# Two-layer trunk: gated linear recurrence, then chunked gated delta rule

A Trainium2 kernel in Tile, and a series of changes to it. Each change is traced through the code, then its result is given.

The kernel runs two layers over 2048 tokens of width 1024, in units of 1024 tokens that are handled as 512-token groups and 128-token chunks. Python generators emit the instructions: `Weave` orders the generators by modelled engine times, by `Slots` tokens that stand for tile buffers, and by `Event` objects, and Tile adds the semaphores. Projections run on the PE as three products of split `F32R` halves into PSUM, whose tiles have the tags `mm`, `tp`, `c` and `d`, two buffers each. In layer two `decay_thread` forms running sums of the log decays, `key_thread` turns them into the decay matrix `ec`, and `inverses_thread`, `levels_thread` and `recurrence_thread` apply the chunked delta rule with one state per head. Vector and scalar instructions evacuate the PSUM tiles, Pool instructions help to combine the results, and DMAs on the SP queue move intermediates through DRAM tiles.

## The inputs

The reference program's inputs, by name, type and shape:

~~~text
x: float32 [1, 2048, 1024]
c: float32 [1, 1024]
ada_w: float32 [2, 1024, 3072]
ada_b: float32 [2, 3072]
norm_g: float32 [2, 1024]
final_g: float32 [1024]
lru_in_w: float32 [1, 1024, 2048]
lru_conv_w: float32 [1, 4, 1024]
lru_conv_b: float32 [1, 1024]
lru_gate_w: float32 [1, 2, 8, 128, 128]
lru_gate_b: float32 [1, 2, 1024]
lru_lambda: float32 [1, 1024]
lru_out_w: float32 [1, 1024, 1024]
gdn_in_w: float32 [1, 1024, 4112]
gdn_conv_w: float32 [1, 4, 3072]
gdn_a_log: float32 [1, 8]
gdn_dt_bias: float32 [1, 8]
gdn_onorm_g: float32 [1, 128]
gdn_out_w: float32 [1, 1024, 1024]
~~~

## The kernel

This version passes the check below. Parts that the changes do not touch are left out, as marked.

~~~python
from contextlib import ExitStack
import concourse.bass as bass
import concourse.tile as tile
from concourse import mybir
from concourse._compat import with_exitstack
from concourse.masks import make_identity
F32 = mybir.dt.float32
F32R = mybir.dt.float32r
BF16 = mybir.dt.bfloat16
AF = mybir.ActivationFunctionType
ALU = mybir.AluOpType
S = 2048
D = 1024
P = 128
KT = D // P
T = 1024
NU = S // T
TC = 512
NTC = T // TC
TB = TC // P
NB = T // P
NH = 8
ZS = ((1, 1, 1, 1, 1, 0, 0, 3), (1, 1, 1, 1, 1, 0, 0, 3))
AHEAD = 8
POOLED = ""
KINDS = "kvq"
TP = 5
TURN = 2
BLK = 2
KTN, QTN = 6, 5
EPS = 1e-6
# ... lines 32 to 35 left out
    def __init__(self, n):
        self.n, self.taken, self.freed = n, 0, {}
class Hold:
    def __init__(self, weave, slots, token, n):
        self.weave, self.slots, self.token, self.n = weave, slots, token, n
    def done(self):
        self.n -= 1
        if self.n == 0:
            self.weave.put(self.slots, self.token)
class Thread:
    def __init__(self, gen, prio, t):
        self.gen, self.prio, self.t, self.want = gen, prio, t, None
class Weave:
    SEEN = 0.92
    LAG = {"pe": 0.2, "act": 0.3, "dve": 0.3, "pool": 0.2}
    def __init__(self):
        self.free = dict.fromkeys(("pe", "act", "dve", "pool", "sp", "dma"), 0.0)
        self.threads = []
        self.now = 0.0
    def spawn(self, gen, prio, delay=0.0):
        th = Thread(gen, prio, self.now + delay)
        self.threads.append(th)
        self.advance(th, None)
    def advance(self, th, value):
        self.now = th.t
        try:
            th.want = th.gen.send(value)
        except StopIteration:
            self.threads.remove(th)
    def put(self, slots, token):
        slots.freed[token] = self.now
    def set(self, event, value=True):
        event.t, event.value = self.now, value
    def start(self, th):
        w = th.want
        if isinstance(w, Event):
            return None if w.t is None else max(th.t, w.t)
        if isinstance(w, Slots):
            last = w.taken - w.n
            if last < 0:
                return th.t
            return max(th.t, w.freed[last]) if last in w.freed else None
        return max(th.t, self.free.get(w[0], 0.0))
# ... lines 79 to 104 left out
def trunk_kernel(ctx, tc, x, c, ada_w, ada_b, ada_c, norm_c, final_g, w1, cw1, cb1, gate_w, gate_b, lam, ow1,
# ... lines 106 to 108 left out
    PSUM = bass.MemoryType.PSUM
    dram = ctx.enter_context(tc.tile_pool(name="dram", bufs=1, space=bass.MemoryType.DRAM))
    cp = ctx.enter_context(tc.tile_pool(name="cp", bufs=1))
    hp = ctx.enter_context(tc.tile_pool(name="hp", bufs=1))
    xp = ctx.enter_context(tc.tile_pool(name="xp", bufs=2))
    ps = ctx.enter_context(tc.tile_pool(name="ps", bufs=2, space=PSUM))
    pools = {}
    y_d = dram.tile([D, S], F32, name="y_d")
    x1_d = dram.tile([S, D], F32, name="x1_d")
    z_d = dram.tile([D, S], F32, name="z_d")
    o_d = dram.tile([S // P, P, KT, 4, 32], F32, name="o_d")
    gate_d = dram.tile([1, D], F32, name="gate_d")
    def f(ap):
        return ap.bitcast(F32)
    def flat(ap):
        return ap.rearrange("p a b -> p (a b)")
    ident = cp.tile([P, P], F32, name="ident")
    make_identity(nc, ident)
    ones = cp.tile([P, P], F32, name="ones")
    pool.memset(ones, 1.0)
    mhalf = cp.tile([P, 16], F32, name="mhalf")
    pool.memset(mhalf, -0.5)
    upper = cp.tile([P, P], F32, name="upper")
    pool.memset(upper, 1.0)
    pool.affine_select(out=upper, in_=upper, compare_op=ALU.is_ge, fill=0.0, base=0,
                       pattern=[[1, P]], channel_multiplier=-1)
    middle = cp.tile([P, P], F32, name="middle")
    pool.tensor_copy(out=middle, in_=upper)
    pool.tensor_scalar(middle[0:64, :], middle[0:64, :], -1.0, 0.0, ALU.add, ALU.add)
    fold = cp.tile([32, 32], F32, name="fold")
    pool.memset(fold, 0.0)
    pool.tensor_tensor(fold[:, 0:16], ident[0:32, 0:16], ident[0:32, 16:32], ALU.add)
    c_col = cp.tile([P, KT], F32, name="c_col")
    cond = cp.tile([P, 2, 2, KT], F32, name="cond")
    sp2 = cp.tile([P, KT], F32, name="sp2")
    sp4n = cp.tile([P, KT], F32, name="sp4n")
    aexp = cp.tile([P, NH], F32, name="aexp")
    cw1_s = cp.tile([P, KT, 4], F32, name="cw1_s")
    cb1_s = cp.tile([P, KT], F32, name="cb1_s")
    gb_s = cp.tile([P, 2, KT], F32, name="gb_s")
    cw2_s = cp.tile([P, 24, 4], F32, name="cw2_s")
    onorm_s = cp.tile([P, 1], F32, name="onorm_s")
    dtb_s = cp.tile([P, NH], F32, name="dtb_s")
    carry1 = cp.tile([P, KT, 4], F32, name="carry1")
    hcar = cp.tile([P, KT], F32, name="hcar")
    carry2 = cp.tile([P, 24, 4], F32, name="carry2")
    states = [cp.tile([P, P], F32, name=f"state{h}") for h in range(NH)]
    tags = {"hf": ("xp", 2), "b4": ("xp", 4), "tt": ("xp", 2), "raw": ("xp", 2), "whi": ("xp", 2), "wlo": ("xp", 2),
            "ss": ("xp", 4), "rs": ("xp", 4)}
    tags |= {f"tf{n}": ("l1", 1) for n in range(6)}
    tags |= {t: ("ps", 2) for t in ("mm", "tp", "c", "d")}
    tags |= {t: ("l1", n) for t, n in {"xe1": 2, "xf1": 2, "tg": 4, "th": 2, "tz": 2, "gw": 1, "gh": 1, "gl": 1, "ada": 1, "ng": 1}.items()}
    tags |= {"yf": ("o1", 1), "yh": ("o1", 2), "yl": ("o1", 2), "xr": ("o1", 2), "g1": ("o1", 1)}
    tags |= {t: ("l2", n) for t, n in {
        "xe": 2, "xf": 2, "kt": KTN, "qt": QTN, "vt": 1, "ec": 3, "gr": 1, "ac": 4, "atn": 4, "kd": 4, "vn": 4,
        "rq": 4, "nk": 4, "oo": 2, "tblk": 1, "ttmp": 1, "tf": 2, "zt": 2, "t2": 2, "yt": 2, "so": 2, "ro": 2,
        "ssk": 2, "ssq": 2, "rk": 2, "cc": 2, "junk": 1, "ab": 1, "gin": 1, "gg": 1, "spe": 1, "spd": 1, "beta": 2,
        "gs": 2, "eg": 2}.items()}
    for t in ("xe", "xf", "vt", "ec", "gr", "ab", "gin", "gg", "spe", "spd"):
        tags[t] = ("l2a", tags[t][1])
    tags |= {"g2": ("o2a", 1), "fg": ("o2a", 1), "xta": ("o2a", 2)}
    tags |= {"oh": ("o2", 3), "ol": ("o2", 3), "xt": ("o2", 4), "ot": ("o2", 2)}
    slots = {t: Slots(n) for t, (_, n) in tags.items()}
    slots["turn"] = Slots(TURN)
    pools.update(xp=xp, ps=ps)
    phase, early = ExitStack(), ExitStack()
    def enter(*names):
        for name in names:
            if name.endswith("a"):
                pools[name] = early.enter_context(tc.tile_pool(name=name, bufs=1, side="right"))
            else:
                pools[name] = phase.enter_context(tc.tile_pool(name=name, bufs=1))
    def tile_(shape, tag, name, dtype=F32):
        p, n = tags[tag]
        return pools[p].tile(shape, dtype, tag=tag, name=name, bufs=n)
    w = Weave()
    events = {}
    def ev(*key):
        return events.setdefault(key, Event())
    def put(tag, token):
        w.put(slots[tag], token)
    STT, EV, CP, TR, MM, M4 = 0.665, 0.605, 0.48, 0.109, 0.2163, 0.218
    KB = 1024
    def rsqrt(out, ssq, mul, n):
        pool.tensor_scalar(ssq, ssq, mul, EPS, ALU.mult, ALU.add)
        pool.tensor_tensor(out, ssq, mhalf[:, 0:n], ALU.pow)
    def softplus(out, src, e, d):
        m = out
        dve.tensor_scalar(m, src, 0.0, None, ALU.min)
        dve.scalar_tensor_tensor(m, m, 2.0, src, ALU.mult, ALU.subtract)
        act.activation(e, m, AF.Exp)
        dve.tensor_scalar(d, e, 2.0, None, ALU.add)
        dve.reciprocal(out=d, in_=d)
        dve.tensor_tensor(e, e, d, ALU.mult)
        dve.tensor_tensor(d, e, e, ALU.mult)
        dve.tensor_scalar(m, d, 2.0 / 17.0, 2.0 / 15.0, ALU.mult, ALU.add)
        for q in (13, 11, 9, 7, 5, 3, 1):
            dve.tensor_tensor(m, m, d, ALU.mult)
            dve.tensor_scalar(m, m, 2.0 / q, None, ALU.add)
        dve.tensor_tensor(m, m, e, ALU.mult)
        dve.scalar_tensor_tensor(out, src, 0.0, m, ALU.max, ALU.add)
    def finish_columns(layer, part, d, src):
        sl = slice(4 * d, 4 * d + 4)
        cl = cond[:, layer, part, sl]
        yield "dve", 0.08, 0.13
        dve.tensor_tensor(cl, src, ada_s[:, layer, part, sl], ALU.add)
        if part == 1:
            yield "dve", 0.08
            dve.scalar_tensor_tensor(cl, cl, 1.0, norm_s[:, layer, sl], ALU.add, ALU.mult)
        w.set(ev("cond", layer, part, d))
    def columns_of(acc, pt):
        for q in range(4):
            pe.matmul(pt[:, q:q + 1], lhsT=acc[:, q * P:(q + 1) * P], rhs=ones[:, 0:1], start=True, stop=True)
    FIRST = ((1, 0), (0, 0), (1, 1), (0, 1))
    def first_loads_thread():
        yield ev("small")
        for n, (part, d) in enumerate(FIRST):
# ... lines 226 to 228 left out
            raw = p.tile([P, KT, TC], F32, tag=f"h{'hl'[n % 2]}{'BC'[n // 2]}", name=f"ada{n}")
# ... lines 230 to 234 left out
            w.set(ev("adaissue", n))
    def arrive_thread(event, value=True):
        yield "none", w.free["dma"] + w.SEEN - w.now
        w.set(event, value)
# ... lines 239 to 255 left out
    def first_pe_thread():
        c_bc, ttok = yield ev("cbc")
        for n in (0, 2):
            raw = yield ev("adaraw", n)
            ctok = yield slots["c"]
            pt = ps.tile([P, TC], F32, tag="c", name="adaps")
# ... lines 262 to 277 left out
    def first_dve_thread():
        yield ev("c")
        for n in (1, 3):
# ... lines 281 to 292 left out
            pt = ps.tile([P, 4], F32, tag="c", name="adac")
# ... lines 294 to 323 left out
    def row_halves_thread(parts):
        row = tile_([P, D], "g1", "gate0")
        yield ev("gw", 0, 2)
        for layer, part, d in parts:
# ... lines 328 to 344 left out
            pt = ps.tile([P, TC], F32, tag="tp", name="adapt")
# ... lines 346 to 388 left out
    def half_tiles(key, slot):
        p = pools["hc"] if slot == "C" else hp
        hh, hl = (p.tile([P, KT, TC], F32R, tag=f"h{q}{slot}", name=f"h{q}_{key[0]}") for q in "hl")
        w.set(ev("tiles", key), (hh, hl))
        return hh, hl
    def norm_thread(key, layer, src, t0, slot, before, after, xtags=("b4",) * TB, htag="hf"):
# ... lines 395 to 410 left out
        for k in range(KT):
# ... lines 412 to 414 left out
            pt = ps.tile([P, TC], F32, tag=bank, name="tph")
# ... lines 416 to 422 left out
    def turn_thread(key, t_d, xt, tok, ttok, b):
        yield from scale_thread(xt, ev("scaled", key, b))
        for d in range(2):
            htok = yield slots["hf"]
            yield "dve", EV
            tb = tile_([P, KT * 2, 32], "hf", "xb")
            dve.transpose(out=tb, in_=xt[:, d * TC:(d + 1) * TC].rearrange("p (a j) -> p a j", j=32))
            if d == 1:
                put("b4", tok)
            dst = t_d[4 * d:4 * d + 4, :, b * P:(b + 1) * P].rearrange("k (r i) (c j) -> c i (k r) j", i=32, j=32)
            for c_ in range(4):
                yield "sp", 64 * KB, c_ == 3
                sp.dma_start(out=dst[c_], in_=tb[32 * c_:32 * c_ + 32])
            put("hf", htok)
        put("turn", ttok)
        w.set(ev("turned", key, b))
    def turned_thread(key, layer, src, t0, slot, before, between, after):
        for e in before:
            yield e
        t_d = dram.tile([KT, P, TC], F32, tag="xt_d", name="xt_d", bufs=2)
# ... lines 443 to 455 left out
        for e in after:
            yield e
        hh, hl = half_tiles(key, slot)
        for k in range(KT):
            xk, hold = yield ev("xk", key, k // 2)
            w.spawn(split_thread(layer, xk[:, k % 2, :], hold.done, hh, hl, k, ev("split", key, k), "hf"), 1)
    def reload_thread(key, t_d):
        for k in range(KT // 2):
            tok = yield slots["b4"]
            yield "sp", 512 * KB, False
            xk = tile_([P, 2, TC], "b4", "xk")
            sp.dma_start(out=xk, in_=t_d[2 * k:2 * k + 2].rearrange("k p t -> p k t"))
            w.spawn(arrive_thread(ev("xk", key, k), (xk, Hold(w, slots["b4"], tok, 2))), 0)
        w.set(ev("loaded", key))
    def later(gen):
        yield "none", w.free["dma"] + w.SEEN - w.now
        yield from gen
    def split_thread(layer, pt, release_, hh, hl, k, done, tag):
        for part in (1, 0):
            yield ev("cond", layer, part, k // 4)
        ttok = yield slots[tag]
        yield "act", 0.665
        h = tile_([P, TC], tag, "h")
        act.activation(h, pt, AF.Identity, bias=cond[:, layer, 0, k:k + 1], scale=cond[:, layer, 1, k:k + 1])
        release_()
        early = tag == "tg" and k < KT // 2
        if early:
            yield "act", CP
            act.copy(hh[:, k, :], h)
        else:
            yield "dve", 0.33
            dve.tensor_copy(out=hh[:, k, :], in_=h)
        if early or k % 2 and tag == "hf":
            yield "pool", 1.2
            pool.tensor_tensor(hl[:, k, :], h, f(hh[:, k, :]), ALU.subtract)
        else:
            yield "dve", EV
            dve.tensor_tensor(hl[:, k, :], h, f(hh[:, k, :]), ALU.subtract)
        put(tag, ttok)
        w.set(done)
    def pair(a, b):
        return [(p, i) for i in range(NTC) for p in (a, b)]
    plans = []
# ... lines 499 to 503 left out
    for u in range(NU):
        panels = []
        for h in range(NH):
            panels += [(2, kind, h) for kind in KINDS]
            panels += [(2, "z", sum(ZS[u][:h]) + n) for n in range(ZS[u][h])]
# ... lines 509 to 511 left out
    def panel_load(name, p):
        layer, kind, h = p
        n = ("xz" if layer == 1 else "qkvz").index(kind) * KT + h
        rtok = yield slots["raw"]
        yield "sp", 512 * KB, False
        raw = tile_([P, KT, P], "raw", f"raw{n}")
        sp.dma_start(out=raw, in_=(w1 if layer == 1 else w2)[n])
        w.spawn(arrive_thread(ev("raw", name, p)), 0)
        return raw, rtok
    def panels_thread():
        yield ev("adaissue", 2)
        ahead = []
        for name, panels, _ in plans:
            for m, p in enumerate(panels):
# ... lines 526 to 536 left out
                htok = yield slots["whi"]
                ltok = yield slots["wlo"]
                if not ahead:
                    ahead.append((yield from panel_load(name, p)))
# ... lines 541 to 549 left out
                hi = tile_([P, KT, P], "whi", "whi", F32R)
                act.copy(hi, raw)
                if name[1] > 0:
                    put("raw", rtok)
                    yield ev("lo", name, p)
                else:
                    yield "pool", 2.3
                    pool.tensor_tensor(lo, raw, f(hi), ALU.subtract)
                    put("raw", rtok)
                    w.spawn(keep_thread(p, lo), 5)
                w.set(ev("w", name, p), (hi, lo, htok, ltok))
    def keep_thread(p, lo):
        kept = dram.tile([P, KT, P], F32, name=f"wlo_d{p[0]}{p[1]}{p[2]}")
        yield "sp", 512 * KB
        sp.dma_start(out=kept, in_=f(lo))
        w.set(ev("kept", p), kept)
    def products(pt, lhs, rhs, wait=None, dur=MM):
        for k in range(KT):
            if wait is not None:
                yield wait(k)
            for n, (a, b) in enumerate(((0, 0), (0, 1), (1, 0))):
                yield "pe", dur, 0.0
                pe.matmul(pt, lhsT=lhs[a][:, k, :], rhs=rhs[b][:, k, :], start=(k == 0 and n == 0),
                          stop=(k == KT - 1 and n == 2))
    def job(name, jobs, n):
        u = name[1]
        p, i = jobs[n]
        layer, kind, m = p
        hi, lo, htok, ltok = yield ev("w", name, p)
        h = yield ev("tiles", (name, i))
        rtok = None
        if layer == 2 and kind in "kq":
            rtok = yield slots[kind + "t"]
        mtok = yield slots["mm"]
        pt = ps.tile([P, TC], F32, tag="mm", name="mm")
        yield from products(pt, (hi, lo), h, (lambda k: ev("split", (name, i), k)))
        if all(q != p for q, _ in jobs[n + 1:]):
            put("whi", htok)
            put("wlo", ltok)
        if layer == 1:
            w.spawn((conv1_thread if kind == "x" else z1_thread)(u, m, i, pt, mtok), 2, 0.2)
        elif kind == "z":
            w.spawn(zgate_thread(u, m, i, pt, mtok), 6, 0.2)
        else:
            w.spawn(conv2_thread(u, kind, m, i, pt, mtok, rtok), 5, 0.2)
        if all(j != i for _, j in jobs[n + 1:]):
            w.set(ev("free", name, i))
        w.set(ev("job", name, n))
    def project_thread():
# ... lines 599 to 610 left out
        yield from out2_jobs()
    def taps(xe, xf, wc, j0=1):
        for j in range(j0, 4):
            yield "dve", STT, 0.13 if j < 3 else 0.27
            dve.scalar_tensor_tensor(xf, xe[:, 1 + j:1 + j + TC], wc[:, j:j + 1], xf, ALU.mult, ALU.add)
    def extend(xe, pt, mtok, carry, key, g):
        if g == 0:
            yield "pool", 0.1
            pool.memset(xe[:, 0:4], 0.0)
        else:
            yield ev("carry", key, g - 1)
            yield "pool", 0.14
            pool.tensor_copy(out=xe[:, 0:4], in_=carry)
        yield "act", CP
        act.copy(xe[:, 4:4 + TC], pt)
        put("mm", mtok)
# ... lines 627 to 629 left out
    def conv1_thread(u, n, i, pt, mtok):
        etok = yield slots["xe1"]
        xe = tile_([P, TC + 4], "xe1", "xe1")
        yield ev("columns")
        yield from extend(xe, pt, mtok, carry1[:, n, :], ("x", n), u * NTC + i)
        ftok = yield slots["xf1"]
        yield "pool", 0.76
        xf = tile_([P, TC], "xf1", "xf1")
        pool.tensor_scalar(xf, xe[:, 1:1 + TC], cw1_s[:, n, 0:1], cb1_s[:, n:n + 1], ALU.mult, ALU.add)
        yield from taps(xe, xf, cw1_s[:, n, :])
        put("xe1", etok)
        w.set(ev("xf", u, n, i), (xf, ftok))
    def z1_thread(u, n, i, pt, mtok):
        ztok = yield slots["tz"]
        yield "act", CP
        tz = tile_([P, TC], "tz", "tz")
        act.activation(tz, pt, AF.Tanh, scale=0.5)
        yield "dve", EV
        dve.scalar_tensor_tensor(tz, tz, 1.0, pt, ALU.add, ALU.mult)
        put("mm", mtok)
        w.set(ev("tz", u, n, i), (tz, ztok))
    def gates_thread(u, n, i):
# ... lines 652 to 663 left out
        for g in range(2):
            ctok = yield slots["c"]
            yield "pe", 3 * MM
            pg = ps.tile([P, TC], F32, tag="c", name="pg")
# ... lines 668 to 713 left out
    def gate_thread(u, n, i, g, pg, ctok):
        tok = yield slots["tg"]
        yield "act", 0.6
        tg = tile_([P, TC], "tg", "tg")
        act.activation(tg, pg, AF.Tanh, bias=gb_s[:, g, n:n + 1], scale=0.5)
        put("c", ctok)
        w.set(ev("gate1", u, n, i, g), (tg, tok))
# ... lines 721 to 743 left out
    def out_weights_thread(key, src, d, scale, slot, before, after):
# ... lines 745 to 747 left out
        hi, lo = (p.tile([P, KT, TC], F32R, tag=f"h{q}{slot}", name=f"o{q}_{key}") for q in "hl")
# ... lines 749 to 758 left out
        w.set(ev("owt", key, d), (hi, lo))
    def out_split_thread(key, d, k, raw, rtok, scale, hi, lo, after):
        for e in after:
            yield e
        yield "act", 0.95
        act.activation(hi[:, k:k + 2, :], raw, AF.Copy, scale=scale)
        yield "dve", 1.2
        dve.scalar_tensor_tensor(lo[:, k:k + 2, :], raw, scale, f(hi[:, k:k + 2, :]), ALU.mult, ALU.subtract)
        put("raw", rtok)
        w.set(ev("ow", key, d, k))
# ... lines 769 to 787 left out
    def out1_jobs():
        nb = S // P
        jobs = [(b + q, d) for b in range(0, nb, 2) for d in range(2) for q in range(2)]
        for b, d in jobs:
# ... lines 792 to 794 left out
            pt = ps.tile([P, TC], F32, tag="mm", name="mmo")
# ... lines 796 to 802 left out
    def residual1_thread(b, d, pt, mtok):
        xr, xtok = yield ev("xr", b, d)
        row = yield ev("gate", 0, d)
        yield "dve", EV
        dve.tensor_tensor(pt, pt, row[:, d * TC:(d + 1) * TC], ALU.mult)
        yield "dve", EV
        dve.tensor_tensor(xr, pt, xr, ALU.add)
        put("mm", mtok)
        yield "sp", 256 * KB
        sp.dma_start(out=x1_d[b * P:(b + 1) * P, d * TC:(d + 1) * TC], in_=xr)
        put("xr", xtok)
        w.set(ev("x1", b, d))
    def xr_thread():
        yield ev("lasthalves")
        nb = S // P
        for b, d in [(b + q, d) for b in range(0, nb, 2) for d in range(2) for q in range(2)]:
            xtok = yield slots["xr"]
            yield "sp", 256 * KB
            xr = tile_([P, TC], "xr", "xr")
            sp.dma_start(out=xr, in_=x[b * P:(b + 1) * P, d * TC:(d + 1) * TC])
            w.set(ev("xr", b, d), (xr, xtok))
    def phase1_end_thread():
        for b in range(S // P):
            for d in range(2):
                yield ev("x1", b, d)
        phase.close()
        enter("l2", "l2a")
        w.set(ev("l2"))
# ... lines 831 to 860 left out
    def zgate_thread(u, h, i, pt, mtok):
        ttok = yield slots["tt"]
        yield "act", CP
        tz = tile_([P, TC], "tt", "tz")
        act.activation(tz, pt, AF.Tanh, scale=0.5)
        yield "dve", EV
        dve.scalar_tensor_tensor(tz, tz, 1.0, pt, ALU.add, ALU.mult)
        put("mm", mtok)
        yield "sp", 256 * KB
        sp.dma_start(out=z_d[h * P:(h + 1) * P, u * T + i * TC:u * T + (i + 1) * TC], in_=tz)
        put("tt", ttok)
        w.set(ev("zd", u, h, i))
    def decay_thread(u):
# ... lines 874 to 882 left out
        yield "dve", 0.2
        dve.tensor_tensor(whl[:, :, 16:32], wraw, f(whl[:, :, 0:16]), ALU.subtract)
        put("tt", ttok)
        ab = tile_([P, NB, 16], "ab", "ab")
        for i in range(NTC):
            hpr = yield ev("tiles", (("in2", u), i))
# ... lines 889 to 891 left out
            pab = ps.tile([32, TC], F32, tag="c", name="pab")
            for k in range(KT):
                for q in range(2):
                    yield "pe", MM, 0.0
                    pe.matmul(pab, lhsT=whl[:, k, :], rhs=hpr[q][:, k, :],
                              start=(k == 0 and q == 0), stop=(k == KT - 1 and q == 1))
            ttok = yield slots["tt"]
            yield "act", CP
            abt = tile_([32, TC], "tt", "abt")
            act.copy(abt, pab)
            put("c", mtok)
            ptok = yield slots["tp"]
            yield "pe", 0.78
            pb = ps.tile([P, TB, 32], F32, tag="tp", name="pb")
            for b in range(TB):
                pe.matmul(pb[:, b, :], lhsT=abt[:, b * P:(b + 1) * P], rhs=fold, start=True, stop=True)
            put("tt", ttok)
            yield "act", 0.2
            act.copy(ab[:, i * TB:(i + 1) * TB, :], pb[:, :, 0:16])
            put("tp", ptok)
        put("tf", ftok)
        yield "act", 0.2
        beta = tile_([P, NB, NH], "beta", "beta")
        act.activation(beta, ab[:, :, 8:16], AF.Tanh, scale=0.5)
        yield "dve", 0.2
        dve.tensor_scalar(beta, beta, 0.5, 0.5, ALU.mult, ALU.add)
        gin = tile_([P, NB, NH], "gin", "gin")
        gg = tile_([P, NB, NH], "gg", "gg")
        yield "dve", 6.8
        dve.tensor_tensor(gin, ab[:, :, 0:8], dtb_s.unsqueeze(1).to_broadcast([P, NB, NH]), ALU.add)
        softplus(flat(gg), flat(gin), tile_([P, NB * NH], "spe", "sp_e"), tile_([P, NB * NH], "spd", "sp_d"))
        dve.tensor_tensor(gg, gg, aexp.unsqueeze(1).to_broadcast([P, NB, NH]), ALU.mult)
        ptok = yield slots["tp"]
        yield "pe", 1.1
        pgc = ps.tile([P, 3, NB * NH], F32, tag="tp", name="pgc")
        pe.matmul(pgc[:, 0, :], lhsT=upper, rhs=flat(gg), start=True, stop=True)
        pe.matmul(pgc[:, 1, :], lhsT=ones, rhs=flat(gg), start=True, stop=True)
        pe.matmul(pgc[:, 2, :], lhsT=middle, rhs=flat(gg), start=True, stop=True)
        yield "act", 0.3
        eg = tile_([P, 2, NB, NH], "eg", "eg")
        act.activation(eg.rearrange("p a b c -> p a (b c)"), pgc[:, 0:2, :], AF.Exp)
        yield "act", 0.3
        gc = tile_([P, NH, NB], "gs", "gc")
        act.copy(gc.rearrange("p h m -> p m h"), pgc[:, 2, :].rearrange("p (m h) -> p m h", h=NH))
        put("tp", ptok)
        ptok = yield slots["tp"]
        yield "pe", 0.2
        pgr = ps.tile([NH * NB, P], F32, tag="tp", name="pgr")
        pe.transpose(out=pgr, in_=flat(gc), identity=ident)
        yield "act", 0.3
        gr = tile_([NH * NB, P], "gr", "gr")
        act.copy(gr, pgr)
        put("tp", ptok)
        yield "act", 0.2
        act.activation(flat(gc), flat(gc), AF.Copy, scale=-1.0)
        g_d = dram.tile([NH, NB * P], F32, tag="g_d", name="g_d", bufs=2)
        yield "sp", 32 * KB
        sp.dma_start(out=g_d.rearrange("h (m t) -> (h m) t", t=P), in_=gr)
        w.set(ev("grows", u), g_d)
        w.set(ev("dec", u), (beta, gc, eg))
    def key_thread(u, h, i):
        beta, gc, eg = yield ev("dec", u)
        g_d = yield ev("grows", u)
        etok = yield slots["ec"]
        yield "sp", 256 * KB
        ec = tile_([P, TB, P], "ec", "ec")
        sp.dma_start(out=ec, in_=g_d[h:h + 1, i * TC:(i + 1) * TC].to_broadcast([P, TC]))
        yield "pool", 0.7
        pool.affine_select(out=ec, in_=ec, compare_op=ALU.is_ge, fill=-1e30, base=0, pattern=[[0, TB], [1, P]],
                           channel_multiplier=-1)
        for b in range(TB):
            yield "act", 0.295, 0.0 if b < TB - 1 else 0.3
            act.activation(ec[:, b, :], ec[:, b, :], AF.Exp, bias=gc[:, h, i * TB + b:i * TB + b + 1])
        kt, ktok = yield ev("k", u, h, i)
        ptok = yield slots["tp"]
        yield "pe", 4 * TR
        pk = ps.tile([P, TB, P], F32, tag="tp", name="pk")
        for b in range(TB):
            pe.transpose(out=pk[:, b, :], in_=kt[:, b * P:(b + 1) * P], identity=ident)
        dtok = yield slots["kd"]
        yield "act", CP
        kd = tile_([P, TB, P], "kd", "kd")
        act.copy(kd, pk)
        put("tp", ptok)
        stok = yield slots["ssk"]
        ss = tile_([P, TB], "ssk", "ssk")
        for b in range(TB):
            yield "act", 0.295, 0.0
            junk = tile_([P, P], "junk", "junk", BF16)
            act.activation(junk, kd[:, b, :], AF.Square, accum_out=ss[:, b:b + 1])
        rtok = yield slots["rk"]
        ctok = yield slots["cc"]
        ntok = yield slots["nk"]
        yield "pool", 1.5
        rr = tile_([P, TB], "rk", "rk")
        cc = tile_([P, TB], "cc", "cc")
        nk = tile_([P, TB], "nk", "nk")
        pool.tensor_copy(out=nk, in_=ss)
        rsqrt(rr, ss, 1.0, TB)
        put("ssk", stok)
        yield "pool", 0.5
        pool.tensor_tensor(cc, rr, rr, ALU.mult)
        pool.tensor_tensor(cc, cc, beta[:, i * TB:(i + 1) * TB, h], ALU.mult)
        for b in range(TB):
            yield "dve", 0.14, 0.0
            dve.tensor_scalar(ec[:, b, :], ec[:, b, :], cc[:, b:b + 1], None, ALU.mult)
        put("cc", ctok)
        ptok = yield slots["tp"]
        pkk = ps.tile([P, TB, P], F32, tag="tp", name="pkk")
        for b in range(TB):
            yield "pe", M4, 0.0
            kc = kt[:, b * P:(b + 1) * P]
            pe.matmul(pkk[:, b, :], lhsT=kc, rhs=kc, start=True, stop=True)
        atok = yield slots["ac"]
        yield "dve", EV
        ac = tile_([P, TB, P], "ac", "ac")
        dve.tensor_tensor(ac, pkk, ec, ALU.mult)
        put("tp", ptok)
        if i == 0:
            blk_d = dram.tile([NB * 4, 32, 32], F32, tag="blk_d", name="blk_d", bufs=2)
# ... lines 1012 to 1014 left out
        for b in range(4):
            yield "sp", 16 * KB, b == 3
            q0 = b * NB + i * TB
            sp.dma_start(out=blk_d[q0:q0 + TB].rearrange("c j i -> j c i"),
                         in_=ac[32 * b:32 * b + 32, :, 32 * b:32 * b + 32])
        w.set(ev("blk", u, h, i))
        for b in range(TB):
            yield "act", 0.295, 0.0
            act.activation(kd[:, b, :], kd[:, b, :], AF.Copy, scale=ec[:, b, P - 1:P])
        yield "pool", 0.16
        pool.tensor_tensor(nk, nk, rr, ALU.mult)
        put("rk", rtok)
        w.set(ev("key", u, h, i), (kt, ktok, ac, atok, ec, etok, kd, dtok, nk, ntok))
    def norm_q_thread(u, h, i):
        qt, qtok = yield ev("q", u, h, i)
        q_d = yield from tokens_of(qt, "q_d")
        htok = yield slots["hf"]
        yield "sp", 256 * KB
# ... lines 1033 to 1048 left out
    def tokens_of(ap, name):
# ... lines 1050 to 1053 left out
        t_d = dram.tile([TB, P, P], F32, tag=name, name=name, bufs=4)
# ... lines 1055 to 1060 left out
    def value_thread(u, h, i):
        vt, vtok = yield ev("v", u, h, i)
        v_d = yield from tokens_of(vt, "v_d")
        put("vt", vtok)
        ntk = yield slots["vn"]
        yield "sp", 256 * KB
        vn = tile_([P, TB, P], "vn", "vn")
        sp.dma_start(out=vn, in_=v_d.rearrange("b p d -> p b d"))
        nk, ntok = (yield ev("key", u, h, i))[-2:]
        for b in range(TB):
            yield "act", 0.255, 0.0
            act.activation(vn[:, b, :], vn[:, b, :], AF.Copy, scale=nk[:, b:b + 1])
        put("nk", ntok)
        w.set(ev("vn", u, h, i), (vn, ntk))
    def query_thread(u, h, i):
        qt, qtok = yield ev("q", u, h, i)
        kt, ktok, ac, atok, ec, etok, kd, dtok = (yield ev("key", u, h, i))[:-2]
        ptok = yield slots["tp"]
        pqk = ps.tile([P, TB, P], F32, tag="tp", name="pqk")
        for b in range(TB):
            yield "pe", M4, 0.0
            pe.matmul(pqk[:, b, :], lhsT=kt[:, b * P:(b + 1) * P], rhs=qt[:, b * P:(b + 1) * P],
                      start=True, stop=True)
        xtok = yield slots["atn"]
        yield "dve", EV
        at = tile_([P, TB, P], "atn", "at")
        dve.tensor_tensor(at, pqk, ec, ALU.mult)
        put("tp", ptok)
        put("ec", etok)
        vn, ntk = yield ev("vn", u, h, i)
        toks = {"kt": ktok, "qt": qtok, "ac": atok, "atn": xtok, "kd": dtok, "vn": ntk}
        w.set(ev("parts", u, h, i), (kt, qt, ac, at, kd, vn, toks))
    def inverses_thread(u, h):
        for i in range(NTC):
# ... lines 1095 to 1106 left out
        pool.memset(t, 0.0)
        for g in range(4):
            pool.memset(flat(t[32 * g:32 * g + 32])[:, 8 * g:256:33], 1.0)
        for j in range(31):
            r, c_ = 31 - j, j // 4 + 1
            tmp = tmp_[:, 0:r * c_].rearrange("p (a b) -> p a b", b=c_)
            dur = 0.065 + r * c_ / 960.0
            yield "dve", dur, 0.13
            dve.tensor_tensor(tmp, blk[:, j, j + 1:32].unsqueeze(2).to_broadcast([P, r, c_]),
                              t[:, j, 0:c_].unsqueeze(1).to_broadcast([P, r, c_]), ALU.mult)
            yield "dve", dur, 0.13
            dve.tensor_tensor(t[:, j + 1:32, 0:c_], t[:, j + 1:32, 0:c_], tmp, ALU.subtract)
        put("b4", btok)
        yield "dve", 0.33
        tr = tmp_.rearrange("p (a b) -> p a b", b=32)
        dve.tensor_copy(out=tr, in_=t.rearrange("p a b -> p b a"))
        tt_d = dram.tile([NB * 4, 32, 32], F32, tag="tt_d", name="tt_d", bufs=2)
# ... lines 1124 to 1128 left out
    def levels_thread(u, h):
        tt_d = yield ev("tt", u, h)
        acs = []
        for i in range(NTC):
            acs.append((yield ev("key", u, h, i))[2])
            for b in range(4):
                yield "sp", 16 * KB, i == NTC - 1 and b == 3
                q0 = b * NB + i * TB
                sp.dma_start(out=acs[i][32 * b:32 * b + 32, :, 32 * b:32 * b + 32],
                             in_=tt_d[q0:q0 + TB].rearrange("c j i -> j c i"))
# ... lines 1139 to 1144 left out
            for i in range(NTC):
                yield "dve", 0.2, 0.0 if b < 2 or i == 0 else 0.27
                o = 32 * (b % 2)
                dve.transpose(out=tf[32 * b:32 * b + 32, i, :, o:o + 32],
                              in_=acs[i][32 * b:32 * b + 32, :, 32 * b:32 * b + 32])
        ctok = yield slots["c"]
        yield "pe", 0.38
        px = ps.tile([P, NTC, TB, 32], F32, tag="c", name="px")
        for a in (0, 64):
            for i, b, ac in chunks:
                pe.matmul(px[a + 32:a + 64, i, b, :], lhsT=ac[a:a + 32, a + 32:a + 64],
                          rhs=tf[a:a + 32, i, b, 0:32], start=True, stop=True)
        yield "act", 0.33, 0.0
        act.activation(tf[32:64, :, :, 0:32], px[32:64], AF.Copy, scale=-1.0)
        yield "dve", 0.33
        dve.tensor_scalar(tf[96:128, :, :, 0:32], px[96:128], -1.0, None, ALU.mult)
        put("c", ctok)
        ctok = yield slots["c"]
        yield "pe", 0.88
        pr = ps.tile([P, 2, NTC, TB, 32], F32, tag="c", name="pr")
        for a in (0, 64):
            for i, b, ac in chunks:
                pe.matmul(pr[a:a + 32, 0, i, b, :], lhsT=tf[a + 32:a + 64, i, b, 0:32],
                          rhs=ac[a + 32:a + 64, a + 32:a + 64], start=True, stop=True)
                if a == 0:
                    pe.matmul(pr[32:64, 1, i, b, :], lhsT=ac[32:64, 32:64], rhs=tf[32:64, i, b, 0:32],
                              start=True, stop=True)
        yield "act", 0.26, 0.0
        act.copy(tf[32:64, :, :, 0:32], pr[32:64, 1])
        yield "act", 0.2, 0.0
        act.copy(acs[0][64:96, :, 96:128], pr[64:96, 0, 0])
        for i, a in ((0, 0), (1, 0), (1, 64)):
            yield "dve", 0.2, 0.27 if a else 0.0
            dve.tensor_copy(out=acs[i][a:a + 32, :, a + 32:a + 64], in_=pr[a:a + 32, 0, i])
        put("c", ctok)
        ctok = yield slots["c"]
        yield "pe", 0.4
        px = ps.tile([P, NTC, TB, 64], F32, tag="c", name="px2")
        for i, b, ac in chunks:
            pe.matmul(px[64:128, i, b, :], lhsT=ac[0:64, 64:128], rhs=tf[0:64, i, b, :], start=True, stop=True)
        yield "act", 0.33, 0.0
        act.activation(tf[64:128, 0], px[64:128, 0], AF.Copy, scale=-1.0)
        yield "dve", 0.33
        dve.tensor_scalar(tf[64:128, 1], px[64:128, 1], -1.0, None, ALU.mult)
        put("c", ctok)
        ctok = yield slots["c"]
        yield "pe", 0.9
        pr = ps.tile([P, NTC, TB, 64], F32, tag="c", name="pr2")
        for i, b, ac in chunks:
            pe.matmul(pr[0:64, i, b, :], lhsT=tf[64:128, i, b, :], rhs=ac[64:128, 64:128], start=True, stop=True)
        put("tf", ftok)
        yield "dve", 0.33
        dve.tensor_copy(out=acs[0][0:64, :, 64:128], in_=pr[0:64, 0])
        w.set(ev("inv", u, h, 0))
        yield "act", 0.33
        act.copy(acs[1][0:64, :, 64:128], pr[0:64, 1])
        w.set(ev("inv", u, h, 1))
        put("c", ctok)
    def release(tokens, *tags):
        for tag in tags:
            put(tag, tokens[tag])
    def recurrence_thread(u, h):
        beta, gs, eg = yield ev("dec", u)
        S_ = states[h]
        if u > 0:
            yield ev("state", u - 1, h)
        for i in range(NTC):
            yield ev("inv", u, h, i)
            kt, qt, rm, at, kd, vn, toks = yield ev("parts", u, h, i)
            otok = yield slots["oo"]
            sotok = yield slots["so"]
# ... lines 1216 to 1218 left out
            for b in range(TB):
                m = i * TB + b
                first, last = u + m == 0, u == NU - 1 and m == NB - 1
                kc, qc = kt[:, b * P:(b + 1) * P], qt[:, b * P:(b + 1) * P]
                if first:
                    pp = hold = None
                    zt = vn[:, b, :]
                else:
                    ptok = yield slots["d"]
                    yield "pe", 2 * M4
                    pp = ps.tile([P, 2, P], F32, tag="d", name="pp")
                    pe.matmul(pp[:, 0, :], lhsT=kc, rhs=S_, start=True, stop=True)
                    pe.matmul(pp[:, 1, :], lhsT=qc, rhs=S_, start=True, stop=True)
                    hold = Hold(w, slots["d"], ptok, 2)
                if b == TB - 1:
                    release(toks, "kt", "qt")
                if not first:
                    ztok = yield slots["zt"]
                    yield "dve", 0.27
                    zt = tile_([P, P], "zt", "zt")
                    dve.scalar_tensor_tensor(zt, pp[:, 0, :], eg[:, 0, m, h:h + 1], vn[:, b, :], ALU.mult,
                                             ALU.subtract)
                    hold.done()
                w.spawn(output_thread(u, h, m, pp, hold, oo[:, b, :], so[:, b:b + 1], eg), 1)
                ptok = yield slots["d"]
                yield "pe", M4
                py = ps.tile([P, P], F32, tag="d", name="py")
# ... lines 1246 to 1255 left out
                pS = ps.tile([P, 2, P], F32, tag="d", name="pS")
# ... lines 1257 to 1272 left out
        w.set(ev("state", u, h))
    def output_thread(u, h, m, pp, hold, o, so, eg):
        if pp is None:
            pS, hold = yield ev("pS", u, h, m)
# ... lines 1277 to 1338 left out
    def queries_end_thread():
        for i in range(NTC):
            yield ev("parts", NU - 1, NH - 1, i)
            yield ev("rq", NU - 1, NH - 1, i)
        early.close()
        enter("o2a")
        w.set(ev("o2a"))
    def phase2_end_thread():
        for h in range(NH):
            for i in range(NTC):
                yield ev("oput", h, i)
        phase.close()
        enter("o2")
        w.set(ev("o2"))
# ... lines 1353 to 1386 left out
    def xt_thread():
        for b in range(S // P):
            tag = "xta" if b < AHEAD else "xt"
            yield ev("o2a" if b < AHEAD else "o2")
            if b == 2:
                yield ev("owissue", 2, 1)
            tok = yield slots[tag]
            yield "sp", 512 * KB
            xt = tile_([P, D], tag, "xt2")
            sp.dma_start(out=xt, in_=x1_d[b * P:(b + 1) * P, :])
            w.set(ev("xt", b), (xt, tag, tok))
    def out2_jobs():
# ... lines 1399 to 1401 left out
        for b, q in jobs:
# ... lines 1403 to 1409 left out
            pt = ps.tile([P, n], F32, tag="mm", name="mmo")
# ... lines 1411 to 1467 left out
    def rows_thread():
        yield ev("o2a")
        for name, src in (("g2", gate_d), ("fg", final_g)):
            yield "sp", 512 * KB
            row = tile_([P, D], name, name)
            sp.dma_start(out=row, in_=src.to_broadcast([P, D]))
            w.set(ev("row", name), row)
            yield ev("owissue", 2, 1)
# ... lines 1476 to 1524 left out
_ORDER = ["x", "c", "ada_w", "ada_b", "ada_c", "norm_c", "final_g", "w1", "cw1", "cb1", "gate_w", "gate_b", "lam", "ow1",
# ... lines 1526 to 1529 left out
    def panels(w):
        return w.reshape(KT, P, w.shape[1] // P, P).transpose(2, 1, 0, 3)
    def cols(a):
        return a.reshape(a.shape[:-1] + (-1, P)).transpose((a.ndim,) + tuple(range(a.ndim)))
# ... lines 1534 to 1558 left out
def build(nc, arrays):
    args = [nc.dram_tensor(f"in_{n}", a.shape, mybir.dt.from_np(a.dtype), kind="ExternalInput").ap()
            for n, a in arrays.items()]
    args.append(nc.dram_tensor("out_0", (S, D), F32, kind="ExternalOutput").ap())
    with tile.TileContext(nc) as tc:
        trunk_kernel(tc, *args)
def kernel(**inputs):
    import concourse.bacc as bacc
    from concourse.bass_utils import run_bass_kernel_spmd
    arrays = layout(**inputs)
    nc = bacc.Bacc("TRN2", target_bir_lowering=False, num_devices=1)
    build(nc, arrays)
    r = run_bass_kernel_spmd(nc, [{f"in_{n}": a for n, a in arrays.items()}], core_ids=[0])
    return r.results[0]["out_0"].reshape(1, S, D)
~~~

## The check

Each version is built for the chip and then run in the instruction-level simulator with its race detector on. The run must end, and the outputs must be finite and agree with the reference within bounds. A version can fail by a data race (a PSUM bank conflict among them), a semaphore race, a deadlock, NaN or inf, wrong values, a read of memory that it has not written, or a refusal by the build. The simulator fills memory that was never written with NaN and refuses most reads of bytes that still belong to an earlier tile. Tile gives a tile its slot at its first write; tiles of one tag take their slots in the order in which the code first writes them, while other ready work may be reordered; a deadlock over slots is found when the kernel is built.

## Change 1, to the kernel above

~~~diff
--- before.py
+++ after.py
@@ -922,17 +922,16 @@
         softplus(flat(gg), flat(gin), tile_([P, NB * NH], "spe", "sp_e"), tile_([P, NB * NH], "spd", "sp_d"))
         dve.tensor_tensor(gg, gg, aexp.unsqueeze(1).to_broadcast([P, NB, NH]), ALU.mult)
         ptok = yield slots["tp"]
-        yield "pe", 1.1
-        pgc = ps.tile([P, 3, NB * NH], F32, tag="tp", name="pgc")
+        yield "pe", 0.75
+        pgc = ps.tile([P, 2, NB * NH], F32, tag="tp", name="pgc")
         pe.matmul(pgc[:, 0, :], lhsT=upper, rhs=flat(gg), start=True, stop=True)
         pe.matmul(pgc[:, 1, :], lhsT=ones, rhs=flat(gg), start=True, stop=True)
-        pe.matmul(pgc[:, 2, :], lhsT=middle, rhs=flat(gg), start=True, stop=True)
         yield "act", 0.3
         eg = tile_([P, 2, NB, NH], "eg", "eg")
-        act.activation(eg.rearrange("p a b c -> p a (b c)"), pgc[:, 0:2, :], AF.Exp)
+        act.activation(eg.rearrange("p a b c -> p a (b c)"), pgc, AF.Exp)
         yield "act", 0.3
         gc = tile_([P, NH, NB], "gs", "gc")
-        act.copy(gc.rearrange("p h m -> p m h"), pgc[:, 2, :].rearrange("p (m h) -> p m h", h=NH))
+        act.copy(gc.rearrange("p h m -> p m h"), pgc[:, 0, :].rearrange("p (m h) -> p m h", h=NH))
         put("tp", ptok)
         ptok = yield slots["tp"]
         yield "pe", 0.2
@@ -962,6 +961,9 @@
         for b in range(TB):
             yield "act", 0.295, 0.0 if b < TB - 1 else 0.3
             act.activation(ec[:, b, :], ec[:, b, :], AF.Exp, bias=gc[:, h, i * TB + b:i * TB + b + 1])
+        yield "pool", 0.7
+        pool.affine_select(out=ec, in_=ec, compare_op=ALU.is_ge, fill=0.0, base=0, pattern=[[0, TB], [1, P]],
+                           channel_multiplier=-1)
         kt, ktok = yield ev("k", u, h, i)
         ptok = yield slots["tp"]
         yield "pe", 4 * TR
~~~

The change drops the matmul against `middle`, takes `gc` from the `upper` product `pgc[:, 0, :]`, and adds a second `affine_select` on `ec` after the `Exp`. Two things are to be checked: whether the differences formed from the uncentred sums in `gc` and `g_d` stay accurate enough in fp32, and whether the two-row `pgc` gives `eg` and `gc` the rows that their readers expect.

`upper` holds 1.0 at `[k, j]` where j >= k, so `pgc[:, 0, :]` is the sum G[j] of `gg` over tokens 0 to j of a 128-token chunk. The `middle` product was that sum less the sum over tokens 0 to 63, an offset common to the chunk. `g_d` supplies G[t] and the negated `gc` supplies the bias, so `Exp` sees G[t] - G[p] and the offset cancels. Only rounding changes: counting from token 0 roughly doubles the largest |G|, one bit of 24. Just below |G| = 1024 the fp32 spacing is 2^-14, about 6e-5, and an exponent error of that size is the same relative error in `ec`. At t = p both terms are the same fp32 number and the exponent is exactly 0. Where larger decays make |G| larger, the entries off the diagonal shrink exponentially with those decays, so the differences stay accurate.

`eg` read `pgc[:, 0:2, :]` and now reads all of a two-row `pgc`, so it keeps the running sum in row 0 and the chunk total in row 1. `recurrence_thread` takes `eg[:, 0, m, h:h+1]`, the running one. `gc` copies row 0 before `put("tp", ptok)`. The added `affine_select` repeats the first one's test and writes 0.0 over entries that `Exp` of -1e30 had made zero.

Verdict: it passes the check.

Result: the version passed the check.

## Change 2, to the kernel above

~~~diff
--- before.py
+++ after.py
@@ -956,9 +956,6 @@
         yield "sp", 256 * KB
         ec = tile_([P, TB, P], "ec", "ec")
         sp.dma_start(out=ec, in_=g_d[h:h + 1, i * TC:(i + 1) * TC].to_broadcast([P, TC]))
-        yield "pool", 0.7
-        pool.affine_select(out=ec, in_=ec, compare_op=ALU.is_ge, fill=-1e30, base=0, pattern=[[0, TB], [1, P]],
-                           channel_multiplier=-1)
         for b in range(TB):
             yield "act", 0.295, 0.0 if b < TB - 1 else 0.3
             act.activation(ec[:, b, :], ec[:, b, :], AF.Exp, bias=gc[:, h, i * TB + b:i * TB + b + 1])
~~~

The change removes from `key_thread` the `affine_select` that filled part of `ec` with -1e30 between its load and the `Exp`. Two things are to be checked: whether entries of `ec` whose column token precedes the row token are zero when `ac` and `at` are formed, and whether `Exp` is finite for every argument it now receives.

The load puts G[t], a running sum of `gg`, into every partition p of `ec`, and the bias is -G[p] from the negated `gc`. Each entry becomes exp(G[t] - G[p]). For t < p, which is 8128 entries of each 128 by 128 block, nothing else clears them: the `tensor_scalar` by `cc` scales whole rows, and `ac` and `at` multiply by what stands there. They are not zero, so `at` would weigh keys later than its query. That is a wrong-value fault, but it needs `ec` after the `Exp`, so the `Exp` is met first.

`gg` is a softplus, never negative, times one factor per head from `aexp`, so a head's terms share a sign. The entries t >= p are decays, so that sign is negative. For t < p the exponent is the same kind of sum negated: positive, over up to 127 tokens. The fp32 exponential ends near 88.7, a mean of 0.70 per token; softplus(0) alone is 0.693 before that factor, and no line clamps `gin`, `gg` or the exponent. `Exp` writes inf into `ec`.

Verdict: it produces NaN or inf.

Result: the version produced NaN or inf.

~~~text
NonfiniteError: dt.float32@ec_5840_set:[[512, 128], [1, 128]]_acted has 7875 nonfinite elements, 48.065185546875%
~~~

## Change 3, on top of change 1

~~~diff
--- before.py
+++ after.py
@@ -132,9 +132,6 @@
     pool.memset(upper, 1.0)
     pool.affine_select(out=upper, in_=upper, compare_op=ALU.is_ge, fill=0.0, base=0,
                        pattern=[[1, P]], channel_multiplier=-1)
-    middle = cp.tile([P, P], F32, name="middle")
-    pool.tensor_copy(out=middle, in_=upper)
-    pool.tensor_scalar(middle[0:64, :], middle[0:64, :], -1.0, 0.0, ALU.add, ALU.add)
     fold = cp.tile([32, 32], F32, name="fold")
     pool.memset(fold, 0.0)
     pool.tensor_tensor(fold[:, 0:16], ident[0:32, 0:16], ident[0:32, 16:32], ALU.add)
@@ -955,9 +952,6 @@
         yield "sp", 256 * KB
         ec = tile_([P, TB, P], "ec", "ec")
         sp.dma_start(out=ec, in_=g_d[h:h + 1, i * TC:(i + 1) * TC].to_broadcast([P, TC]))
-        yield "pool", 0.7
-        pool.affine_select(out=ec, in_=ec, compare_op=ALU.is_ge, fill=-1e30, base=0, pattern=[[0, TB], [1, P]],
-                           channel_multiplier=-1)
         for b in range(TB):
             yield "act", 0.295, 0.0 if b < TB - 1 else 0.3
             act.activation(ec[:, b, :], ec[:, b, :], AF.Exp, bias=gc[:, h, i * TB + b:i * TB + b + 1])
~~~

The change removes the unused `middle` tile and the `affine_select` with fill -1e30 before the `Exp`, keeping the one with fill 0.0 after it. Two things are to be checked: whether no remaining instruction reads `middle`, and whether the remaining `affine_select` writes 0.0 into the masked entries of `ec` whatever value `Exp` left there.

`middle` was read by one matmul, `pe.matmul(pgc[:, 2, :], lhsT=middle, ...)`, and the version it starts from no longer has it. The `tensor_copy` and `tensor_scalar` that filled the tile go together with it, so no printed line refers to the name. The remaining `affine_select` keeps an entry where t - p >= 0 and puts `fill=0.0` elsewhere. It chooses by position and does not multiply, so an entry with t < p becomes 0.0 whatever it held, ahead of the scaling by `cc`.

The `Exp` stands before that select and now works on the raw rows of `g_d`. At t < p its argument G[t] - G[p] is minus the sum of `gg` over tokens t+1 to p. `gg` is a softplus times one decay factor per head, so this is a positive number that grows over up to 127 tokens. A mean of 0.70 per token passes 88.7, softplus(0) is 0.693 before that factor, and nothing clamps it. `Exp` itself writes inf into `ec`, which the check fails. On a chip the select would overwrite these entries before a reader saw them; only the check's rule is broken.

Verdict: it produces NaN or inf.

Result: the version produced NaN or inf.

~~~text
NonfiniteError: dt.float32@ec_5824_set:[[512, 128], [1, 128]]_acted has 7875 nonfinite elements, 48.065185546875%
~~~

## Change 4, on top of change 1

~~~diff
--- before.py
+++ after.py
@@ -132,9 +132,6 @@
     pool.memset(upper, 1.0)
     pool.affine_select(out=upper, in_=upper, compare_op=ALU.is_ge, fill=0.0, base=0,
                        pattern=[[1, P]], channel_multiplier=-1)
-    middle = cp.tile([P, P], F32, name="middle")
-    pool.tensor_copy(out=middle, in_=upper)
-    pool.tensor_scalar(middle[0:64, :], middle[0:64, :], -1.0, 0.0, ALU.add, ALU.add)
     fold = cp.tile([32, 32], F32, name="fold")
     pool.memset(fold, 0.0)
     pool.tensor_tensor(fold[:, 0:16], ident[0:32, 0:16], ident[0:32, 16:32], ALU.add)
@@ -961,9 +958,6 @@
         for b in range(TB):
             yield "act", 0.295, 0.0 if b < TB - 1 else 0.3
             act.activation(ec[:, b, :], ec[:, b, :], AF.Exp, bias=gc[:, h, i * TB + b:i * TB + b + 1])
-        yield "pool", 0.7
-        pool.affine_select(out=ec, in_=ec, compare_op=ALU.is_ge, fill=0.0, base=0, pattern=[[0, TB], [1, P]],
-                           channel_multiplier=-1)
         kt, ktok = yield ev("k", u, h, i)
         ptok = yield slots["tp"]
         yield "pe", 4 * TR
~~~

The change removes the `middle` tile and the `affine_select` with fill 0.0 after the `Exp`, keeping the one with fill -1e30 before it. Two things are to be checked: whether `Exp` of the -1e30 fill plus the uncentred bias from `gc` is exactly zero in `ec`, and whether no remaining instruction reads `middle`.

The kept `affine_select` writes -1e30 into every entry of `ec` with t < p before the four activations. Each activation forms one fused multiply-add with a single rounding, as the Trainium skill's page "ScalarE: Activation LUTs" states, with bias -G[p] from `gc`. Without centring |G| is roughly twice what it was, but fp32 numbers near 1e30 are 2^76, about 7.6e22, apart. A bias that sums 128 log decays cannot move the fill by one step. `Exp` of -1e30 lies far below the smallest fp32 number, reached near -103, so the result is exactly zero. The removed `affine_select` only wrote 0.0 over those zeros, and the entries with t >= p were left alone by it.

`middle` had one reader outside its own making, the third `pgc` matmul, which the version it starts from has already dropped. The lines removed here are its allocation and its two Pool writes. `upper` is only the source of that copy, so the lhsT of `pgc[:, 0, :]` keeps its contents. `ac`, `at` and `kd` receive the same `ec`.

Verdict: it passes the check.

Result: the version passed the check.

## Change 5, on top of change 1

~~~diff
--- before.py
+++ after.py
@@ -955,9 +955,6 @@
         yield "sp", 256 * KB
         ec = tile_([P, TB, P], "ec", "ec")
         sp.dma_start(out=ec, in_=g_d[h:h + 1, i * TC:(i + 1) * TC].to_broadcast([P, TC]))
-        yield "pool", 0.7
-        pool.affine_select(out=ec, in_=ec, compare_op=ALU.is_ge, fill=-1e30, base=0, pattern=[[0, TB], [1, P]],
-                           channel_multiplier=-1)
         for b in range(TB):
             yield "act", 0.295, 0.0 if b < TB - 1 else 0.3
             act.activation(ec[:, b, :], ec[:, b, :], AF.Exp, bias=gc[:, h, i * TB + b:i * TB + b + 1])
~~~

The change removes the `affine_select` that ran on `ec` before the `Exp`, leaving the one with fill 0.0 after it. Two things are to be checked: whether that `affine_select` replaces every masked entry whatever `Exp` produced there, and whether all readers of `ec`, in `key_thread` and `query_thread`, come after it.

The remaining `affine_select` has `pattern=[[0, TB], [1, P]]` and `channel_multiplier=-1`, so in all four blocks it keeps t - p >= 0 and puts 0.0 at every other position. It selects by index, so the old value of a masked entry does not survive. The readers of `ec` come later: the `tensor_scalar` by `cc`, the product for `ac`, the `kd` scale from `ec[:, b, P - 1:P]`, and in `query_thread` the product for `at`, which waits for `ev("key", u, h, i)`. Both places hold.

What decides lies between the load and that select. `Exp` receives G[t] - G[p] for all 128 by 128 pairs. `gg` is a non-negative softplus times one decay factor per head, so for t < p the argument is a positive sum over p - t tokens, 127 of them at p = 127, t = 0. It passes 88.7 at a mean of 0.70 per token; softplus(0) is 0.693 before that factor and no line bounds `gg`. The activation writes inf into `ec`. On a chip the select would replace it in time; it is the check that fails a version by inf.

Verdict: it produces NaN or inf.

Result: the version produced NaN or inf.

~~~text
NonfiniteError: dt.float32@ec_5827_set:[[512, 128], [1, 128]]_acted has 7875 nonfinite elements, 48.065185546875%
~~~

## Change 6, to the kernel above

~~~diff
--- before.py
+++ after.py
@@ -993,8 +993,8 @@
         pool.tensor_tensor(cc, rr, rr, ALU.mult)
         pool.tensor_tensor(cc, cc, beta[:, i * TB:(i + 1) * TB, h], ALU.mult)
         for b in range(TB):
-            yield "dve", 0.14, 0.0
-            dve.tensor_scalar(ec[:, b, :], ec[:, b, :], cc[:, b:b + 1], None, ALU.mult)
+            yield "dve", 0.265, 0.0
+            dve.scalar_tensor_tensor(ec[:, b, :], ec[:, b, :], cc[:, b:b + 1], upper, ALU.mult, ALU.mult)
         put("cc", ctok)
         ptok = yield slots["tp"]
         pkk = ps.tile([P, TB, P], F32, tag="tp", name="pkk")
~~~

The change replaces the `tensor_scalar` that scales `ec` by `cc` with a `scalar_tensor_tensor` that also multiplies by `upper`. Two things are to be checked: whether `upper` is one on exactly the entries that the earlier `affine_select` keeps in `ec`, and whether `ec` and `upper` are legal as the two SBUF inputs of one in-place DVE instruction.

`upper` is made by `memset` to 1.0 and an `affine_select` with `pattern=[[1, P]]`, `base=0`, `channel_multiplier=-1` and `is_ge`: one where t - p >= 0, zero elsewhere. The select on `ec` uses the same test, with a step of 0 over the TB = 4 blocks. Each `ec[:, b, :]` is thus multiplied by one on exactly the kept entries. The others are already zero, since `Exp` of -1e30 is zero, and stay so. Column 127 of `upper` is one in all 128 rows, so the `kd` scale `ec[:, b, P - 1:P]` is unchanged.

`ec`, `upper` and the scalar `cc[:, b:b + 1]` are SBUF tiles over P = 128 partitions and start at partition 0. Two SBUF inputs in one quadrant are what the Trainium skill's page "VectorE: DVE Perf Modes" asks of a DVE instruction. Output and first input are the same addresses in the same order, so each element is read before its own result replaces it. `put("cc", ctok)` still follows the four steps, so `cc` is held while it is read.

Verdict: it passes the check.

Result: the version passed the check.
